# A change to a kernel

A Trainium2 kernel in raw Bass for eight cores. Each change is traced through the code before it is run; then its result is given, and at the end why.

## The inputs

From the reference program:

~~~python
D_MODEL = 1024
BATCH = 2
SEQ = 16384
DEPTH = 1
HEAD_DIM = 128
DIL_PAIRS = ((128, 1), (512, 4), (2048, 16))
A_HEADS_PER_GROUP = 2
A_HEADS = A_HEADS_PER_GROUP * len(DIL_PAIRS)
B_Q_HEADS = 4
B_KV_HEADS = 2
B_WINDOW = 128
M_HEADS = 4
N_MEM = 256
D_FF = 2816
ROPE_THETA = 10000.0
BLOCK = 128
EPS = 1e-6
NEG_INF = -1e30
A_WIDTH = A_HEADS * HEAD_DIM
A_OUT = A_HEADS_PER_GROUP * HEAD_DIM
B_WIDTH = B_Q_HEADS * HEAD_DIM
B_KV_WIDTH = B_KV_HEADS * HEAD_DIM
M_WIDTH = M_HEADS * HEAD_DIM
D_IN = 3 * A_WIDTH + B_WIDTH + 2 * B_KV_WIDTH + M_WIDTH
IN_SPLITS = tuple(np.cumsum([A_WIDTH, A_WIDTH, A_WIDTH, B_WIDTH, B_KV_WIDTH, B_KV_WIDTH]).tolist())
kernel_name = "hybrid_dilated_swa_sink_memory_macaron"
def setup_inputs(seed: int = 0) -> dict:
    key = jax.random.key(seed)
    ks = jax.random.split(key, 24)
    f = jnp.float32
    def w(k, shape, fan_in):
        return jax.random.normal(k, (DEPTH,) + shape, f) * fan_in ** -0.5
    def gain(k):
        return 1.0 + 0.1 * jax.random.normal(k, (DEPTH, D_MODEL), f)
    return {
        "x": jax.random.normal(ks[0], (BATCH, SEQ, D_MODEL), f),
        "mem": jax.random.normal(ks[1], (BATCH, N_MEM, D_MODEL), f),
        "ffn1_norm_pre": gain(ks[2]),
        "ffn1_w_in": w(ks[3], (D_MODEL, 2 * D_FF), D_MODEL),
        "ffn1_w_out": w(ks[4], (D_FF, D_MODEL), D_FF),
        "ffn1_norm_post": gain(ks[5]),
        "mix_norm_pre": gain(ks[6]),
        "w_in": w(ks[7], (D_MODEL, D_IN), D_MODEL),
        "sinks": 0.5 * jax.random.normal(ks[8], (DEPTH, B_Q_HEADS), f),
        "mem_norm": gain(ks[9]),
        "w_mem_kv": w(ks[10], (D_MODEL, 2 * M_WIDTH), D_MODEL),
        "w_gate": w(ks[11], (D_MODEL, 3 * D_MODEL), D_MODEL),
        "b_gate": 0.01 * jax.random.normal(ks[12], (DEPTH, 3 * D_MODEL), f),
        "w_o_a": w(ks[13], (A_OUT, D_MODEL), A_OUT),
        "w_o_b": w(ks[14], (B_WIDTH, D_MODEL), B_WIDTH),
        "w_o_m": w(ks[15], (M_WIDTH, D_MODEL), M_WIDTH),
        "w_out": w(ks[16], (D_MODEL, D_MODEL), D_MODEL),
        "mix_norm_post": gain(ks[17]),
        "ffn2_norm_pre": gain(ks[18]),
        "ffn2_w_in": w(ks[19], (D_MODEL, 2 * D_FF), D_MODEL),
        "ffn2_w_out": w(ks[20], (D_FF, D_MODEL), D_FF),
        "ffn2_norm_post": gain(ks[21]),
    }
~~~

## The kernel

This version passes the check below. Parts that the changes do not touch are left out, as marked.

~~~python
import contextlib
import numpy as np
import concourse.bass as bass
import concourse.mybir as mybir
from concourse.bass_utils import run_bass_kernel_spmd
F32 = mybir.dt.float32
BF16 = mybir.dt.bfloat16
ALU = mybir.AluOpType
AF = mybir.ActivationFunctionType
D = 1024
DFF = 2816
NF = 22
TT = 512
NHALO = 4
NOWN = 8
NTILE = NHALO + NOWN
NTOK = NTILE * TT
# ... lines 18 to 72 left out
def kv_uses(i, full):
    s = [("av0", ("v", i, 1, 3))] if full else []
    s += [("av1", ("v", i, 2, 3))]
    s += [("bv", ("v", i, 3, 3)), ("ak0", ("proj", i, "k1", 1))] if full else []
    s += [("ak1", ("proj", i, "k2", 1))]
    s += [("bk", ("proj", i, "k3", 1))] if full else []
    return s
def piece_uses():
# ... lines 81 to 83 left out
    for i in range(NHALO, NTILE):
        s += kv_uses(i, True)
        s += [("aq0", ("proj", i, "q", 3)), ("aq1", ("proj", i, "q", 5)), ("bq", ("proj", i, "q", 9)), ("mq", ("proj", i, "q", 13))]
        if i + 1 < NTILE:
            s += ffn_uses(1, (i + 1,))
        before = ffn_uses(2, (i - 1,)) if i > NHALO else []
# ... lines 90 to 106 left out
    def tick(self, event, by=1):
        self.now += by
        self.at[event] = self.now
        return self.sem, by
class Queue:
# ... lines 112 to 114 left out
    def wait_ge(self, signal, event):
        if signal.counted is None:
            return
        value = signal.counted[event]
        if self.passed.get(signal, 0) < value:
            self.e.wait_ge(signal.sem, value)
            self.passed[signal] = value
def carve(base, lo, dt, chunks, width=TT):
    size = chunks * width * (4 if dt == F32 else 2)
    ap = base[:, lo // 2:(lo + size) // 2]
    if dt == F32:
        ap = ap.bitcast(F32)
    return ap.rearrange("p (c t) -> p c t", t=width)
class Memory:
    def __init__(self, nc, st):
# ... lines 130 to 137 left out
        self.csd = nc.dram_tensor("cs", [NTILE, 128, 2 * TT], F32, kind="ExternalInput").ap()
# ... lines 139 to 152 left out
        self.masks = sb("masks_sb", [128, NMASK], BF16)
        self.gains = sb("gains_sb", [128, 7, 8], F32)
        self.ghalf = sb("ghalf_sb", [128, 2, 8], F32)
        self.bgate = sb("bgate_sb", [128, 24], F32)
        self.esink = sb("esink_sb", [128, 4], F32)
        self.hb = sb("hb_sb", [128, 1], F32)
        U = [sb("U%d" % k, [128, 8, TT], F32) for k in range(2)]
        self.R = sb("R", [128, 4, TT], F32)
        self.XN = [sb("XN%d" % k, [128, 8, TT], BF16) for k in range(3)]
        self.acc = {k: sb("acc" + k, [128, TT], F32) for k in "ms"}
        self.sq = {k: sb("sq" + k, [128, 2, TT], BF16) for k in "ms"}
        self.rstd = {k: sb("rstd_" + k, [128, TT], F32) for k in "pq"}
        self.mkT = sb("mkT", [128, 4, 256], BF16)
        self.mv = sb("mv", [128, 2, 4, 129], BF16)
        self.rden = sb("rden", [128, 2, 4], F32)
        self.wslot = [sb("wslot%d" % s, [128, SLOT], BF16) for s in range(NSLOT)]
        self.sg = sb("sg", [128, 2, TT], F32)
        self.Pb = sb("Pb", [128, 4, TT], BF16)
        self.ra = sb("ra", [128, 2, TT], F32)
        hid = sb("hid", [128, NF * TT], BF16)
        att = sb("att", [128, 16 * TT], BF16)
        ring = sb("ring", [128, 19466], BF16)
        pair = st.enter_context(nc.psum_tensor("ps67", [128, 2, TT], F32))
        self.ps = [st.enter_context(nc.psum_tensor("ps%d" % k, [128, TT], F32))[:] for k in range(6)] + [pair[:, 0, :], pair[:, 1, :]]
        self.pair = pair[:]
        self.hid = [carve(hid, 0, BF16, NF), carve(ring, 16384, BF16, NF)]
        self.merged, self.th, self.gacc, self.gtmp = [], [], [], []
        for base in (hid, ring):
            self.merged.append(carve(base, 0, BF16, 8))
            self.th.append(carve(base, 8192, F32, 3))
# ... lines 183 to 189 stand in the diff
        self.memn = carve(att, 8192, BF16, 8, 256)
        self.U = [U[0][:], U[1][:], carve(att, 0, F32, 8)]
        self.cst = {"A": self.sg[:], "B": self.Pb[:].rearrange("p c t -> p (c t)").bitcast(F32).rearrange("p (c t) -> p c t", t=TT)}
        self.K, self.V = {}, {}
        for s in range(5):
            self.K[2, s] = carve(ring, 4096 * s, BF16, 2)
            self.V[2, s] = carve(ring, 4096 * s + 2048, BF16, 4, 256)
        for s in range(2):
            self.K[1, s] = carve(ring, 20480 + 4096 * s, BF16, 2)
            self.V[1, s] = carve(ring, 20480 + 4096 * s + 2048, BF16, 4, 256)
        for g, lo in ((0, 28672), (3, 33792)):
            w = VW[g]
            self.K[g, 0] = carve(ring, lo, BF16, 2)
            self.K[g, "p"] = carve(ring, lo + 2048, BF16, 2, 128)
            self.V[g, 0] = carve(ring, lo + 2560, BF16, 4, 2 * w)
            self.V[g, "p"] = carve(ring, lo + 2560 + 16 * w, BF16, 1, 2 * w)
    def piece_f32(self, nm):
        used = self.used[nm]
        return self.wf[128 * self.offs[nm]:128 * (self.offs[nm] + used)].rearrange("(p n) -> p n", n=used)
    def piece_bf16(self, nm):
        return self.wsc[self.pid[nm]][:, 0:self.used[nm]]
VW = {0: 128, 1: 128, 2: 128, 3: 129}
STRIDED = {0: False, 1: True, 2: True, 3: False}
LOOK = 2
LAG = 2
QHEADS = (("aq0", 512, 4, True), ("aq1", 256, 2, True), ("bq", 512, 4, True), ("mq", 512, 4, False))
MAIN = (0, 1, 2, 3, 6, 7)
MAIN_FFN = (0, 1, 2, 3)
AUX = (4, 5)
U_MIX, U_X, U_HALO = 0, 1, 2
# ... lines 220 to 224 left out
def in_blocks(ap):
    return ap.rearrange("p (c n) -> p n c", c=4)
# ... lines 227 to 250 left out
class Walk:
# ... lines 252 to 260 left out
    def next_bank(self):
        b = self.main_pool[self.banks_taken % len(self.main_pool)]
        self.banks_taken += 1
        return b
    def next_aux(self):
        return AUX[self.rotate("aux", 2)[1]]
    def rotate(self, what, n):
        k = self.turn.get(what, 0)
        self.turn[what] = k + 1
        return k, k % n
# ... lines 271 to 277 left out
    def piece_loads(self, upto):
        pass
    def piece_begins(self, k):
        pass
    def cast_background(self):
        pass
# ... lines 284 to 289 left out
    def run_phase(self, main, sides=(), cast=None):
        pace = [[g, rates, 0.0] for g, rates in sides]
        for label in main:
            self.casts_due += (cast or {}).get(label, 0.0)
# ... lines 294 to 301 left out
    def drain(self, g):
        for _ in g:
            pass
    def schedule(self):
# ... lines 306 to 309 left out
        self.run_phase(self.ffn(1, [0, 1], [0, 1], second), [(third, {"in6": 2, "in7": 1, "in8": 1, "in9": 1, "in10": 1, "out": 1})],
                       cast={"out": 0.15})
# ... lines 312 to 316 left out
        self.run_phase(self.ffn(1, [2], [2]), [(post, {"in": 1.6, "out": 1.6})], cast={"in": 0.14, "out": 0.14})
# ... lines 318 to 323 left out
        self.run_phase(self.ffn(1, [3], [0]), [(post, {"in": 1.25, "out": 1.25})], cast={"in": 0.14, "out": 0.14})
# ... lines 325 to 329 left out
        self.run_phase(self.ffn(1, [4], [1]), [(post, {"in": 1.25, "out": 1.25})], cast={"in": 0.14, "out": 0.14})
# ... lines 331 to 340 left out
        for i in range(NHALO, NTILE - 1):
# ... lines 342 to 348 left out
            if own:
                sides.append((mixed, {"in": 0.75, "out": 0.65}))
            self.run_phase(self.ffn(1, [i + 1], [U_X]), sides, cast={"in": 0.15, "out": 0.15} if first else {"in": 0.25, "out": 0.25})
            post = self.post_steps("post1", i + 1, U_X, (i + 1) % 3)
            if own:
                self.drain(mixed)
                self.run_phase(self.ffn(2, [i - 1], [U_MIX]), [(att, {"in": 0.7, "out": 0.6}), (post, {"in": 0.75, "out": 0.65})], cast={"in": 0.2})
# ... lines 356 to 362 left out
            if i + 2 < NTILE:
                pre = self.pre_steps("pre1", i + 2, U_X, (i + 2) % 3)
                if own:
                    self.load_x(i + 2, U_X, "kept")
                    sides.append((pre, {"gate": 0.5, "wout": 1}))
# ... lines 368 to 371 left out
            self.run_phase(self.merge(i), sides, cast={"gate": 0.12, "wout": 0.12})
# ... lines 373 to 401 left out
    def finish(self):
        pass
    def start_loads(self):
        pass
    def const_loads(self):
        pass
    def value_ones(self):
        pass
    def load_x(self, i, u, after):
        pass
    def load_cs(self, i, which):
        pass
    def load_mem(self):
        pass
    def store_y(self, i, u):
        pass
    def save_prev(self, i, g):
        pass
# ... lines 420 to 422 left out
    def ffn_up(self, w, ts, second=None):
        for j in range(11):
            wt = self.next_piece("f%d_in%d" % (w, j))
            for t, i in enumerate(ts):
                if second is not None and t == 1 and j == 0:
                    self.drain(second)
                for half in range(2):
                    f = 2 * j + half
                    bg, bu = self.next_bank(), self.next_bank()
                    self.ffn_in(w, i, t, f, wt, bg, bu, self.rotate("silu", 2)[1])
                    if second is not None and j == 0 and t == 0:
# ... lines 434 to 436 left out
    def ffn_down(self, w, ts, us):
        for o in range(8):
            wt = self.next_piece("f%d_out%d" % (w, o))
            for t, i in enumerate(ts):
                b = self.next_bank()
                yield from self.ffn_out(w, i, t, o, wt, b, us[t])
    def ffn_in(self, w, i, t, f, wt, bg, bu, k):
        pass
# ... lines 445 to 447 left out
    def add_square(self, which, norm, c):
        pass
    def split_sum(self, which, norm):
        pass
    def sum_products(self, which, norm, b, ncols):
        pass
    def stat_fin(self, which, norm, b, ncols):
        pass
    def statistics(self, which, norm, ncols=TT):
# ... lines 457 to 465 left out
    def post_steps(self, norm, i, u, xn):
# ... lines 467 to 470 left out
        for c in range(8):
# ... lines 472 to 474 left out
            if xn is not None:
                self.post_square(norm, i, u, c - 1)
            yield
        if xn is not None:
# ... lines 479 to 484 left out
        after = (NEXT_NORM[norm], i)
# ... lines 486 to 495 left out
    def late_square(self, norm, i, u, c):
        pass
# ... lines 498 to 502 left out
    def residual(self, norm, i, r):
        pass
    def keep(self, norm, i, u):
        pass
    def post_chunk(self, norm, i, u, c):
        pass
    def square_chunk(self, norm, u, c, after, ncols):
        pass
    def pre_steps(self, norm, i, u, xn, ncols=TT):
# ... lines 512 to 517 left out
    def norm_steps(self, norm, i, u, xn, ncols=TT):
# ... lines 519 to 522 left out
    def norm_chunk(self, norm, i, u, xn, c, ncols):
        pass
    def kv_proj(self, i, cst, groups, flush=True):
        full = len(groups) > 1
        if full:
            w = self.next_piece("av0")
            for g in (0, 1):
                yield from self.proj_v(i, w, 512, 256 * g, g)
        w = self.next_piece("av1")
        yield from self.proj_v(i, w, 256, 0, 2)
        if full:
            w = self.next_piece("bv")
            yield from self.proj_v(i, w, 256, 0, 3)
            w = self.next_piece("ak0")
            for hd in range(4):
                g, hh = hd // 2, hd % 2
                self.proj_fm(i, w, 512, hd * 128, cst, self.m.K[g, kslot(g, i)][:, hh, :], ("k%d" % g, hh), STRIDED[g])
                yield "qk"
        w = self.next_piece("ak1")
        for hh in range(2):
            self.proj_fm(i, w, 256, hh * 128, cst, self.m.K[2, kslot(2, i)][:, hh, :], ("k2", hh), True)
            yield "qk"
        if full:
            w = self.next_piece("bk")
            for hh in range(2):
                self.proj_fm(i, w, 256, hh * 128, cst, self.m.K[3, 0][:, hh, :], ("k3", hh), False)
                yield "qk"
        if flush:
            self.rope_flush()
            yield "qk"
    def proj_v(self, i, w, ncols, col0, g):
        for tb in range(4):
            self.proj_v_block(i, w, ncols, col0, g, tb, self.next_bank())
            yield "v"
    rope_waiting = None
# ... lines 558 to 575 stand in the diff
    def project(self, i):
        yield from self.kv_proj(i, "A", (0, 1, 2, 3), flush=False)
        at = 0
        for nm, ncols, nh, rope in QHEADS:
            w = self.next_piece(nm)
            for hd in range(nh):
                self.proj_fm(i, w, ncols, hd * 128, "A" if rope else None, self.m.qT[:, at, :], ("q", at), 2 <= at < 6)
                at += 1
                yield "qk"
    def merge(self, i):
        for o in range(8):
            w = self.next_piece("go%d" % o)
            for br in range(3):
                bg, bp = self.next_bank(), self.next_bank()
                self.gate(i, br, o, w, bg, bp, self.rotate("th", 3)[1], o % 2)
                yield "gate"
        for mm in range(2):
            w = self.next_piece("wout%d" % mm)
            for o4 in range(4):
                self.mix_out(i, 4 * mm + o4, w, self.next_bank())
                yield "wout"
    def gate(self, i, br, o, w, bg, bp, k, k2):
        pass
    def mix_out(self, i, o, w, b):
        pass
    def attention(self, i):
        flat = []
        for name, h, n in attention_groups():
            for u in range(n):
                flat.append((name, h, u, u == 0, u == n - 1))
        staged, late = [], []
        def values():
# ... lines 608 to 614 left out
            if last:
                t = self.rotate("otm", 2)[1] if name in "bm" else None
                self.head_end(i, name, h, t)
                if name in "bm":
                    late.append([LAG, (name, h, t)])
            return last
        for idx, (name, h, u, first, last) in enumerate(flat):
            b = self.next_aux()
            k = self.rotate("P", 4)[1]
# ... lines 624 to 626 left out
            staged.append((name, h, u, first, last, k))
# ... lines 628 to 640 left out
    def score_unit(self, i, name, h, u, b, k):
        pass
    def mask_unit(self, i, name, h, u, first, last, k):
        pass
    def value_unit(self, i, name, h, u, k, first, last):
        pass
    def head_end(self, i, name, h, t):
        pass
    def transposes(self, i, name, h, t, b):
        pass
    def mem_main(self):
        w = self.next_piece("mem0")
        for h in range(4):
            self.mem_key(h, w, self.next_bank())
            yield "mem"
        w = self.next_piece("mem1")
        for tb in range(2):
            self.mem_value(tb, w, self.next_bank())
            yield "mem"
    def mem_key(self, h, w, b):
        pass
    def mem_value(self, tb, w, b):
        pass
class TensorProgram(Walk):
    def __init__(self, queue, mem, sig):
        super().__init__(queue, mem, sig)
        self.emptied = {}
    def piece_begins(self, k):
        self.q.wait_ge((self.s.first if k < NDIRECT else self.s.slot)[k % NSLOT], ("piece", k))
    def bank_empty(self, b):
        if b in self.emptied:
            self.q.wait_ge(*self.emptied[b])
    def sum_products(self, which, norm, b, ncols):
        q, m, s = self.q, self.m, self.s
        self.bank_empty(b)
        q.wait_ge(s.dve, "ones_s")
        q.wait_ge(s.dve, ("split", which, norm))
        q.e.matmul(m.ps[b][:, 0:ncols], lhsT=m.ones_s[:], rhs=m.sq[which][:, 1, 0:ncols], start=True, stop=False)
        q.e.matmul(m.ps[b][:, 0:ncols], lhsT=m.ones_s[:], rhs=m.sq[which][:, 0, 0:ncols], start=False, stop=True) \
            .then_inc(*s.pe.tick(("sum", which, norm)))
        self.emptied[b] = (s.act, ("ln", norm))
    def ffn_in(self, w, i, t, f, wt, bg, bu, k):
        q, m, s = self.q, self.m, self.s
        wg = wt[:, 0:2048].rearrange("p (c n) -> p c n", n=256)
        wu = wt[:, 2048:4096].rearrange("p (c n) -> p c n", n=256)
        half = f % 2
        xn = m.XN[i % 3]
        self.bank_empty(bg)
        for c in range(8):
            q.wait_ge(s.dve, ("xn", "pre%d" % w, i, c))
            ins = q.e.matmul(m.ps[bg], lhsT=wg[:, c, half * 128:(half + 1) * 128], rhs=xn[:, c, :], start=(c == 0), stop=(c == 7))
        ins.then_inc(*s.pe.tick(("gate_up", w, i, f)))
        self.emptied[bg] = (s.dve, ("gated_up", w, i, f))
        self.bank_empty(bu)
        for c in range(8):
            ins = q.e.matmul(m.ps[bu], lhsT=wu[:, c, half * 128:(half + 1) * 128], rhs=xn[:, c, :], start=(c == 0), stop=(c == 7))
        ins.then_inc(*s.pe.tick(("up", w, i, f)))
        self.emptied[bu] = (s.dve, ("hid", w, i, f))
    def ffn_out(self, w, i, t, o, wt, b, u):
        q, m, s = self.q, self.m, self.s
        wo = wt[:, 0:NF * 128].rearrange("p (c n) -> p c n", n=128)
        self.bank_empty(b)
        for f in range(NF):
            q.wait_ge(s.dve, ("hid", w, i, f))
            ins = q.e.matmul(m.ps[b], lhsT=wo[:, f, :], rhs=m.hid[t][:, f, :], start=(f == 0), stop=(f == NF - 1))
            if f == 10:
                yield "out"
# ... lines 708 to 722 stand in the diff
        self.bank_empty(b)
        for c in range(8):
            q.wait_ge(s.dve, ("xn", "mix", i, c))
            x = m.XN[i % 3][:, c, :]
            x = x.rearrange("p (n c) -> p c n", c=4)[:, tb] if STRIDED[g] else block(x, tb)
            ins = q.e.matmul(m.ps[b][:, 0:256], lhsT=x, rhs=wv[:, c, col0:col0 + 256], start=(c == 0), stop=(c == 7))
        ins.then_inc(*s.pe.tick(("v", i, g, tb)))
        self.emptied[b] = (s.act if tb % 2 == 0 else s.dve, ("value", i, g, tb))
    def score_unit(self, i, name, h, u, b, k):
        q, m, s = self.q, self.m, self.s
        g, row = unit_of(name, u)
        at = q_at(name, h, g)
        self.bank_empty(b)
        if g == "m":
            q.wait_ge(s.act, ("cast", i, "q", at))
            q.wait_ge(s.act, ("mkT", 3))
            ins = q.e.matmul(m.ps[b], lhsT=m.mkT[:, h, 128 * u:128 * (u + 1)], rhs=m.qT[:, at, :], start=True, stop=True)
        else:
            slots, blocks, _, _ = band_rows(i, g)[row]
            kvh = h // 2 if g == 3 else h
            q.wait_ge(s.pool, ("roped", i, "q", at))
            q.wait_ge(s.pool, ("roped", i, "k%d" % g, kvh))
            if "p" in slots:
                q.wait_ge(s.dve, ("prev", i - 1, g))
            for a in range(4):
                kT = m.K[g, slots[a]][:, kvh, :]
                kT = kT if slots[a] == "p" else block(kT, blocks[a])
                ins = q.e.matmul(block(m.ps[b], a), lhsT=kT, rhs=block(m.qT[:, at, :], a), start=(a == 0), stop=(a == 3))
        ins.then_inc(*s.pe.tick(("score", i, name, h, u)))
        self.emptied[b] = (s.act, ("P", i, name, h, u))
    def value_unit(self, i, name, h, u, k, first, last):
# ... lines 754 to 756 left out
        if first:
            self.bank_empty(nb)
            self.bank_empty(db)
# ... lines 760 to 780 left out
        if last:
            if name == "a12":
                self.emptied[nb], self.emptied[db] = (s.act, ("ra", i, h, 0)), (s.act, ("ra", i, h, 1))
            elif name == "a0":
                self.emptied[nb], self.emptied[db] = (s.dve, ("numerator", i, h)), (s.dve, ("denominator", i, h))
            else:
                self.emptied[nb] = self.emptied[db] = (s.dve, ("otm", i, name, h))
    def transposes(self, i, name, h, t, b):
        q, m, s = self.q, self.m, self.s
        self.bank_empty(b)
# ... lines 791 to 795 left out
        self.emptied[b] = (s.act, ("oT", i, name, h))
    def gate(self, i, br, o, w, bg, bp, k, k2):
# ... lines 798 to 801 left out
        self.bank_empty(bg)
# ... lines 803 to 805 left out
        self.emptied[bg] = (s.act, ("tanh", i, o, br))
        self.bank_empty(bp)
        for kc in range(nk):
            q.wait_ge(s.dve if br == 0 else s.act, ("oT", i, name, kc))
            ins = q.e.matmul(m.ps[bp], lhsT=wo[:, kc, :], rhs=m.qT[:, o_at(name, kc), :], start=(kc == 0), stop=(kc == nk - 1))
        ins.then_inc(*s.pe.tick(("branch", i, o, br)))
        self.emptied[bp] = (s.dve, ("gated", i, o, br))
    def mix_out(self, i, o, w, b):
        q, m, s = self.q, self.m, self.s
        wv = w[:, 0:4096].rearrange("p (c n) -> p c n", n=512)
        self.bank_empty(b)
        for c in range(8):
            q.wait_ge(s.dve, ("merged", i, c))
            ins = q.e.matmul(m.ps[b], lhsT=wv[:, c, (o % 4) * 128:(o % 4 + 1) * 128], rhs=m.merged[is_last(i)][:, c, :], start=(c == 0), stop=(c == 7))
        ins.then_inc(*s.pe.tick(("wout", i, o)))
        self.emptied[b] = (s.act, ("mixed", i, o))
    def mem_key(self, h, w, b):
        q, m, s = self.q, self.m, self.s
        wv = w[:, 0:4096].rearrange("p (c n) -> p c n", n=512)
        self.bank_empty(b)
        for c in range(8):
            q.wait_ge(s.dve, ("xn", "mem", 0, c))
            ins = q.e.matmul(m.ps[b][:, 0:256], lhsT=wv[:, c, h * 128:(h + 1) * 128], rhs=m.memn[:, c, :], start=(c == 0), stop=(c == 7))
        ins.then_inc(*s.pe.tick(("mk", h)))
        self.emptied[b] = (s.act, ("mkT", h))
    def mem_value(self, tb, w, b):
        q, m, s = self.q, self.m, self.s
        wv = w[:, 0:4096].rearrange("p (c n) -> p c n", n=512)
        self.bank_empty(b)
        for c in range(8):
            ins = q.e.matmul(m.ps[b], lhsT=m.memn[:, c, tb * 128:(tb + 1) * 128], rhs=wv[:, c, :], start=(c == 0), stop=(c == 7))
        ins.then_inc(*s.pe.tick(("mv", tb)))
        self.emptied[b] = (s.dve, ("mv", tb))
class ScalarProgram(Walk):
# ... lines 840 to 846 stand in the diff
        if c == 0:
            if before is not None:
                q.wait_ge(s.dve, ("split", which, before))
            out = m.acc[which][:, 0:ncols]
        else:
            if c <= 2:
                if before is not None:
                    q.wait_ge(s.pe, ("sum", which, before))
            else:
                q.wait_ge(s.dve, ("added", which, norm, c - 2))
            out = m.sq[which][:, (c - 1) % 2, 0:ncols]
        if c == 7:
            self.norms[which] = norm
        q.e.activation(out=out, in_=src, func=AF.Square, scale=scale).then_inc(*s.act.tick(("square", which, norm, c)))
    scaled = {"p": None, "q": None}
    def stat_fin(self, which, norm, b, ncols):
        q, m, s = self.q, self.m, self.s
        r = "p" if which == "m" else "q"
        q.wait_ge(s.pe, ("sum", which, norm))
        if self.scaled[r] is not None:
            q.wait_ge(s.dve, self.scaled[r])
        self.scaled = {**self.scaled, r: ("xn" if r == "q" else "x", *norm, 7)}
        rstd = m.rstd[r][:, 0:ncols]
        q.e.activation(out=rstd, in_=m.ps[b][:, 0:ncols], func=AF.Ln, bias=EPS, scale=1.0).then_inc(*s.act.tick(("ln", norm)))
        q.wait_ge(s.act, ("ln", norm))
        q.e.activation(out=rstd, in_=rstd, func=AF.Exp, scale=-0.5).then_inc(*s.act.tick(("rstd", norm)))
    def square_chunk(self, norm, u, c, after, ncols):
        q, m, s = self.q, self.m, self.s
        if after is not None:
            q.wait_ge(s.dve, after)
# ... lines 877 to 880 left out
        src = m.memx[:, c, :] if norm[0] == "mem" else m.U[u][:, c, :]
        self.square("s", norm, c, src, ncols)
    def late_square(self, norm, i, u, c):
        q, m, s = self.q, self.m, self.s
        q.wait_ge(s.act, ("F", 1, i, c))
        self.square("m", (norm, i), c, m.U[u][:, c, :])
    def ffn_in(self, w, i, t, f, wt, bg, bu, k):
        q, m, s = self.q, self.m, self.s
        n = len(self.tanhs)
        q.wait_ge(s.pe, ("gate_up", w, i, f))
        if n >= 2:
            q.wait_ge(s.dve, ("hid", *self.tanhs[n - 2]))
        if w == 1 and f == 0:
            self.rotated_free(i)
        elif w == 2 and i == NTILE - 2 and f == 0:
            self.rotated_free(NTILE)
        self.tanhs.append((w, i, f))
        q.e.activation(out=m.sg[:, k, :], in_=m.ps[bg], func=AF.Tanh, scale=0.5).then_inc(*s.act.tick(("tanh", w, i, f)))
    def rotated_free(self, i):
        if i == 3:
            self.q.wait_ge(self.s.dve, ("rope_sin", 0, "k2", 1))
        elif i > 4:
            self.q.wait_ge(self.s.dve, ("rope_sin", i - 1, "q", 9))
    def ffn_out(self, w, i, t, o, wt, b, u):
        q, m, s = self.q, self.m, self.s
        yield "out"
        q.wait_ge(s.pe, ("down", w, i, o))
        if t == 0:
            self.square("m", ("post%d" % w, i), o, m.ps[b])
        if w == 2:
# ... lines 911 to 928 stand in the diff
            return
        q.wait_ge(s.pe, ("v", i, g, tb))
        if g in (0, 3) and i > 3:
            q.wait_ge(s.dve, ("prev", i - 1, g))
        if g == 3 and i == 3:
            q.wait_ge(s.dve, "value_ones")
        out, src = m.V[g, kslot(g, i)][:, tb, :], m.ps[b][:, 0:256]
        if VW[g] != 128:
            out = out.rearrange("p (h d) -> p h d", h=2)[:, :, 0:128]
            src = src.rearrange("p (h d) -> p h d", h=2)
        q.e.copy(out=out, in_=src).then_inc(*s.act.tick(("value", i, g, tb)))
    def score_unit(self, i, name, h, u, b, k):
        q, m, s = self.q, self.m, self.s
        g, row = unit_of(name, u)
        n = len(self.units)
        q.wait_ge(s.pe, ("score", i, name, h, u))
        if n >= 4:
            q.wait_ge(s.pe, ("pv", *self.units[n - 4]))
        self.units.append((i, name, h, u))
        halo = (False,) * 4 if g == "m" else band_rows(i, g)[row][3]
        n_halo = 128 * sum(halo)
        if n_halo:
            ins = q.e.activation(out=m.Pb[:, k, 0:n_halo], in_=m.ps[b][:, 0:n_halo], func=AF.Exp, bias=m.hb[:, 0:1], scale=SCALE)
        if n_halo < TT:
            ins = q.e.activation(out=m.Pb[:, k, n_halo:TT], in_=m.ps[b][:, n_halo:TT], func=AF.Exp, scale=SCALE)
        ins.then_inc(*s.act.tick(("P", i, name, h, u)))
    def head_end(self, i, name, h, t):
        q, m, s = self.q, self.m, self.s
        if name != "a12":
            return
# ... lines 959 to 961 left out
        for k in range(2):
            q.e.copy(out=m.ra[:, k, :].rearrange("p (n c) -> p c n", c=4), in_=m.ps[6 + k].rearrange("p (c n) -> p c n", c=4)) \
                .then_inc(*s.act.tick(("ra", i, h, k)))
    def transposes(self, i, name, h, t, b):
        q, m, s = self.q, self.m, self.s
        q.wait_ge(s.pe, ("turned", i, name, h))
        q.e.copy(out=m.qT[:, o_at(name, h), :], in_=m.ps[b]).then_inc(*s.act.tick(("oT", i, name, h)))
    def gate(self, i, br, o, w, bg, bp, k, k2):
        q, m, s = self.q, self.m, self.s
        n = len(self.gates)
        q.wait_ge(s.pe, ("gate", i, o, br))
        if n >= 3:
            q.wait_ge(s.dve, ("gated", *self.gates[n - 3]))
        self.gates.append((i, o, br))
# ... lines 976 to 991 left out
    def mem_key(self, h, w, b):
        q, m, s = self.q, self.m, self.s
        q.wait_ge(s.pe, ("mk", h))
        q.e.copy(out=m.mkT[:, h, :], in_=m.ps[b][:, 0:256]).then_inc(*s.act.tick(("mkT", h)))
# ... lines 996 to 1000 left out
class VectorProgram(Walk):
# ... lines 1002 to 1008 left out
    def const_loads(self):
        q, m, s = self.q, self.m, self.s
        q.wait_ge(s.const["gains"], "landed")
        q.e.tensor_scalar(out=m.ghalf[:, 0, :], in0=m.gains[:, 1, :], scalar1=0.5, scalar2=None, op0=ALU.mult)
        q.e.tensor_scalar(out=m.ghalf[:, 1, :], in0=m.gains[:, 5, :], scalar1=0.5, scalar2=None, op0=ALU.mult).then_inc(*s.dve.tick("ghalf"))
        q.wait_ge(s.const["bgate"], "landed")
        q.e.tensor_scalar(out=m.bgate[:], in0=m.bgate[:], scalar1=0.5, scalar2=None, op0=ALU.mult).then_inc(*s.dve.tick("bhalf"))
# ... lines 1016 to 1039 left out
    def post_chunk(self, norm, i, u, c):
# ... lines 1041 to 1046 left out
        q.e.scalar_tensor_tensor(out=f, in0=f, scalar=gain[:, c:c + 1], in1=m.rstd["p"][:], op0=ALU.mult, op1=ALU.mult) \
            .then_inc(*s.dve.tick(("scaled", norm, i, c)))
        q.wait_ge(s.dve, ("scaled", norm, i, c))
        slot = self.rotate("residual", 4)[1] // 2
        q.wait_ge(s.r[slot], (norm, i, c // 2))
        q.e.tensor_tensor(out=f, in0=f, in1=m.R[:, 2 * slot + c % 2, :], op=ALU.add).then_inc(*s.dve.tick(("x", norm, i, c)))
    def norm_chunk(self, norm, i, u, xn, c, ncols):
# ... lines 1054 to 1056 left out
        q.wait_ge(s.act, ("rstd", (norm, i)))
        q.wait_ge(s.const["gains"], "landed")
        if c == 0:
            self.xn_free(norm, i)
        if norm in ("mix", "pre2"):
            q.wait_ge(s.dve, ("x", "post1" if norm == "mix" else "postmix", i, c))
        q.e.scalar_tensor_tensor(out=out[:, c, :], in0=src[:, c, :], scalar=m.gains[:, gi, c:c + 1],
                                 in1=m.rstd["q"][:, 0:ncols], op0=ALU.mult, op1=ALU.mult).then_inc(*s.dve.tick(("xn", norm, i, c)))
    def xn_free(self, norm, i):
        q, s = self.q, self.s
        if norm == "mix":
            q.wait_ge(s.pe, ("up", 1, i, 21))
        elif norm == "pre2":
            q.wait_ge(s.pe, ("branch", i, 7, 2))
        elif norm == "pre1" and i >= 3:
            q.wait_ge(s.pe, ("proj", i - 3, "k3" if i == 6 else "k2", 1) if i < 7 else ("up", 2, i - 3, 21))
    def ffn_in(self, w, i, t, f, wt, bg, bu, k):
        q, m, s = self.q, self.m, self.s
        if w == 1 and i >= 3 and f == 4:
            q.wait_ge(s.pool, ("roped", i - 2, "k2", 1) if i < 5 else ("roped", i - 1, "q", 9))
        elif w == 2 and i == NTILE - 2 and f == 4:
            q.wait_ge(s.pool, ("roped", i + 1, "q", 9))
        q.wait_ge(s.act, ("tanh", w, i, f))
        q.e.scalar_tensor_tensor(out=m.sg[:, k, :], in0=m.sg[:, k, :], scalar=1.0, in1=m.ps[bg], op0=ALU.add, op1=ALU.mult) \
            .then_inc(*s.dve.tick(("gated_up", w, i, f)))
        q.wait_ge(s.dve, ("gated_up", w, i, f))
        q.wait_ge(s.pe, ("up", w, i, f))
        q.e.scalar_tensor_tensor(out=m.hid[t][:, f, :], in0=m.sg[:, k, :], scalar=0.5, in1=m.ps[bu], op0=ALU.mult, op1=ALU.mult) \
            .then_inc(*s.dve.tick(("hid", w, i, f)))
    def ffn_out(self, w, i, t, o, wt, b, u):
        yield "out"
# ... lines 1088 to 1105 stand in the diff
            return
        q.wait_ge(s.pe, ("v", i, g, tb))
        if g in (0, 3) and i > 3:
            q.wait_ge(s.dve, ("prev", i - 1, g))
        out, src = m.V[g, kslot(g, i)][:, tb, :], m.ps[b][:, 0:256]
        if VW[g] != 128:
            out = out.rearrange("p (h d) -> p h d", h=2)[:, :, 0:128]
            src = src.rearrange("p (h d) -> p h d", h=2)
        q.e.tensor_copy(out=out, in_=src).then_inc(*s.dve.tick(("value", i, g, tb)))
    def save_prev(self, i, g):
        q, m, s = self.q, self.m, self.s
        if i >= NHALO:
            q.wait_ge(s.pe, ("pv", i, "m", 3, 1))
        q.wait_ge(s.pool, ("roped", i, "k%d" % g, 1))
        q.wait_ge(s.dve, ("value", i, g, 3))
        q.e.tensor_copy(out=m.K[g, "p"][:], in_=m.K[g, 0][:, :, 384:512])
        q.e.tensor_copy(out=m.V[g, "p"][:, 0, :], in_=m.V[g, 0][:, 3, :]).then_inc(*s.dve.tick(("prev", i, g)))
    def mask_unit(self, i, name, h, u, first, last, k):
        q, m, s = self.q, self.m, self.s
        g, row = unit_of(name, u)
        if g == "m":
            return
        mo = band_rows(i, g)[row][2]
        q.wait_ge(s.const["masks"], "landed")
        q.wait_ge(s.act, ("P", i, name, h, u))
        p = m.Pb[:, k, :].rearrange("p (a n) -> p a n", a=4)
        q.e.tensor_tensor(out=p, in0=p, in1=m.masks[:, mo:mo + 128].unsqueeze(1).to_broadcast([128, 4, 128]), op=ALU.min) \
            .then_inc(*s.dve.tick(("masked", i, name, h, u)))
    def head_end(self, i, name, h, t):
        q, m, s = self.q, self.m, self.s
# ... lines 1136 to 1138 left out
        if name == "a0":
# ... lines 1140 to 1148 left out
            q.e.tensor_tensor(out=m.qT[:, o_at(name, h), :], in0=m.ra[:, 0, :], in1=den, op=ALU.mult).then_inc(*s.dve.tick(("oT", i, "a0", h)))
# ... lines 1150 to 1154 left out
        self.otms.append((i, name, h))
# ... lines 1156 to 1165 left out
        q.e.tensor_tensor(out=m.otm[:, t, :].rearrange("p (k b d) -> p k b d", k=2, b=2), in0=v[:, :, :, 0:128],
                          in1=r.unsqueeze(3).to_broadcast([128, 2, 2, 128]), op=ALU.mult).then_inc(*s.dve.tick(("otm", i, name, h)))
    def gate(self, i, br, o, w, bg, bp, k, k2):
# ... lines 1169 to 1173 left out
        if br == 0:
            if o >= 2:
                q.wait_ge(s.dve, ("merged", i, o - 2))
            q.e.scalar_tensor_tensor(out=acc, in0=m.th[is_last(i)][:, k, :], scalar=1.0, in1=m.ps[bp], op0=ALU.add, op1=ALU.mult).then_inc(*s.dve.tick(("gated", i, o, 0)))
# ... lines 1178 to 1180 left out
        q.e.scalar_tensor_tensor(out=tmp, in0=m.th[is_last(i)][:, k, :], scalar=1.0, in1=m.ps[bp], op0=ALU.add, op1=ALU.mult).then_inc(*s.dve.tick(("gated", i, o, br)))
# ... lines 1182 to 1193 left out
class PoolProgram(Walk):
    def __init__(self, queue, mem, sig):
# ... lines 1196 to 1199 left out
        self.cast = 0
# ... lines 1201 to 1206 left out
        self.q.wait_ge(self.s.x[1][1], ("x", 1))
    def piece_loads(self, upto):
        q, m, s = self.q, self.m, self.s
        while self.pieces_begun <= min(upto, NDIRECT - 1):
            k = self.pieces_begun
            nm = self.pieces[k][0]
            if k >= NSLOT:
                q.wait_ge(s.pe, self.pieces[k - NSLOT][1])
                q.wait_ge(s.back[k % NSLOT], ("back", k - NSLOT))
            q.e.dma_start(out=m.wslot[k % NSLOT][:, 0:m.used[nm]], in_=m.piece_f32(nm)).then_inc(*s.first[k % NSLOT].tick(("piece", k), 16))
            self.pieces_begun += 1
    def const_loads(self):
        q, m, s = self.q, self.m, self.s
        q.wait_ge(s.pe, self.pace)
        q.e.dma_start(out=m.masks[:], in_=m.masksd).then_inc(*s.const["masks"].tick("landed", 16))
        q.e.dma_start(out=m.rperm[:], in_=m.rpermd).then_inc(*s.const["rperm"].tick("landed", 16))
    def cast_background(self):
        q, m, s = self.q, self.m, self.s
        k = self.cast
        if k >= len(self.background):
            return
        nm = self.background[k]
        if k >= 2:
            q.wait_ge(s.cast[k % 2], self.background[k - 2])
        q.wait_ge(s.pe, self.pace)
        q.e.dma_start(out=m.piece_bf16(nm), in_=m.piece_f32(nm)).then_inc(*s.cast[k % 2].tick(nm, 16))
        self.cast += 1
    def ffn_in(self, w, i, t, f, wt, bg, bu, k):
        self.pace = ("up", w, i, f)
    def ffn_out(self, w, i, t, o, wt, b, u):
# ... lines 1237 to 1249 stand in the diff
        t0, t1 = m.rt[:, 2 * k3, :], m.rt[:, 2 * k3 + 1, :]
        if len(dst.shape) == 3:
            t0, t1 = t0.rearrange("p (n c) -> p n c", c=4), t1.rearrange("p (n c) -> p n c", c=4)
        q.e.tensor_tensor(out=dst, in0=t0, in1=t1, op=ALU.add).then_inc(*s.pool.tick(("roped", i, *head)))
def cast_order(pieces):
    direct = [nm for nm, _ in pieces[:NDIRECT]]
    return list(dict.fromkeys(nm for nm, _ in pieces if nm not in direct))
class SyncProgram(Walk):
    def __init__(self, queue, mem, sig):
        super().__init__(queue, mem, sig)
        self.pieces_begun = NDIRECT
        self.cast_turn = {nm: k % 2 for k, nm in enumerate(cast_order(self.pieces))}
        self.residuals = []
    def start_loads(self):
        q, m, s = self.q, self.m, self.s
        self.load_x(0, 0, None)
        q.e.dma_start(out=m.gains[:], in_=m.gainsd).then_inc(*s.const["gains"].tick("landed", 16))
        self.load_x(1, 1, None)
        q.e.dma_start(out=m.esink[:], in_=m.sinksd.partition_broadcast(128)).then_inc(*s.const["esink"].tick("landed", 16))
        q.e.dma_start(out=m.bgate[:], in_=m.bgated).then_inc(*s.const["bgate"].tick("landed", 16))
        q.e.dma_start(out=m.hb[:], in_=m.hbd).then_inc(*s.const["hb"].tick("landed", 16))
    def load_x(self, i, u, after):
        q, m, s = self.q, self.m, self.s
        for h in range(2):
            if after == "kept":
                q.wait_ge(s.dve, ("xn", "mix", i - 1, 7))
                q.wait_ge(s.kept["post1"][h], i - 1)
            elif after is not None:
                q.wait_ge(s.dve, after)
            q.e.dma_start(out=m.U[u][:, 4 * h:4 * h + 4, :].rearrange("p c t -> p (c t)"), in_=m.xT[i][:, 2048 * h:2048 * h + 2048]) \
                .then_inc(*s.x[u][h].tick(("x", i), 16))
    def residual(self, norm, i, r):
# ... lines 1282 to 1286 left out
        self.residuals.append((norm, i, r))
# ... lines 1288 to 1300 left out
    def load_cs(self, i, which):
        q, m, s = self.q, self.m, self.s
        if i == 0:
            q.wait_ge(s.dve, ("hid", 1, 2, 21))
        elif i in (2, 3):
            q.wait_ge(s.dve, ("rope_sin", i - 1, "k2", 1))
        elif i == 4:
            q.wait_ge(s.dve, ("hid", 1, 4, 21))
        elif i > 4:
            q.wait_ge(s.dve, ("hid", 2, i - 2, 21) if i > 5 else ("hid", 1, 5, 21))
        q.e.dma_start(out=m.cst[which].rearrange("p c t -> p (c t)"), in_=m.csd[i]).then_inc(*s.cs[which].tick(("cs", i), 16))
# ... lines 1312 to 1327 left out
    def piece_loads(self, upto):
        q, m, s = self.q, self.m, self.s
        while self.pieces_begun <= min(upto, len(self.pieces) - 1):
# ... lines 1331 to 1335 left out
            if nm in self.cast_turn:
                q.wait_ge(s.cast[self.cast_turn[nm]], nm)
# ... lines 1338 to 1345 left out
class Signals:
    def __init__(self, nc, st, counted):
        self.every = []
        def signal(name):
            sig = Signal(st.enter_context(nc.semaphore(name)), None if counted is None else counted[len(self.every)])
            self.every.append(sig)
# ... lines 1352 to 1362 left out
        self.cs = {k: signal("cs%s_landed" % k) for k in "AB"}
# ... lines 1364 to 1366 left out
        self.cast = [signal("weights_cast%d" % k) for k in range(2)]
# ... lines 1368 to 1406 left out
def flat_weights(w):
    ptab = piece_table()
    out = []
    for nm, parts in ptab.items():
# ... lines 1411 to 1415 left out
        out.append(img.reshape(-1))
    return np.concatenate(out)
_CACHE = {}
def make_in_maps(inputs):
# ... lines 1420 to 1430 left out
    for c in range(8):
# ... lines 1432 to 1443 left out
        cs = np.empty((128, 2, NTOK), np.float32)
        cs[0:64, 0] = cos
        cs[64:128, 0] = cos
        cs[0:64, 1] = -sin
        cs[64:128, 1] = sin
# ... lines 1449 to 1451 left out
        cs = np.ascontiguousarray(cs.reshape(128, 2, NTILE, TT).transpose(2, 0, 1, 3)).reshape(NTILE, 128, 2 * TT)
        mt = np.ascontiguousarray(mem[b].T.reshape(8, 128, 256).transpose(1, 0, 2)).reshape(128, 8 * 256)
        m.update(xT=xt, cs=cs, hb=hbv, memT=mt, masks=masks, rperm=rp, gains=gains,
                 bgate=bg, sinks=sinks)
        in_maps.append(m)
# ... lines 1457 to 1469 left out
~~~

## The check

Each version is built for the chip and then run in the instruction-level simulator with its race detector on. The run must end, and the outputs must be finite and agree with the reference within bounds. A version can fail by a data race, a semaphore race, a deadlock, NaN or inf, wrong values, a read of memory that it has not written, or a refusal by the build. The simulator fills memory that was never written with NaN and refuses most reads of bytes that still belong to an earlier tile.

## Change 1, to the kernel above

~~~diff
--- before.py
+++ after.py
@@ -183,7 +183,6 @@
             self.gacc.append(carve(base, 14336, F32, 2))
             self.gtmp.append(carve(base, 18432, F32, 2))
         self.rt = carve(hid, 4096, F32, 6)
-        self.xb = carve(hid, 16384, F32, 2)
         self.qT = carve(att, 0, BF16, 14)
         self.otm = carve(att, 14336, BF16, 2)
         self.memx = carve(att, 0, F32, 8, 256)
@@ -558,18 +557,18 @@
     def proj_fm(self, i, w, ncols, col0, cst, dst, head, strided):
         rope = cst is not None
         b = self.next_bank()
-        k = self.rotate("rope", 2)[1] if rope else None
-        self.proj_head(i, w, ncols, col0, b, k, dst, head)
+        b2 = self.next_bank() if rope else None
+        self.proj_head(i, w, ncols, col0, b, b2, dst, head)
         self.rope_flush()
         if rope:
-            self.rope_waiting = (i, b, k, in_blocks(dst) if strided else dst, cst, head)
+            self.rope_waiting = (i, b, b2, in_blocks(dst) if strided else dst, cst, head)
     def rope_flush(self):
         if self.rope_waiting is not None:
             held, self.rope_waiting = self.rope_waiting, None
             self.rope_head(*held)
-    def proj_head(self, i, w, ncols, col0, b, k, dst, head):
-        pass
-    def rope_head(self, i, b, k, dst, cst, head):
+    def proj_head(self, i, w, ncols, col0, b, b2, dst, head):
+        pass
+    def rope_head(self, i, b, b2, dst, cst, head):
         pass
     def proj_v_block(self, i, w, ncols, col0, g, tb, b):
         pass
@@ -708,15 +707,20 @@
         ins.then_inc(*s.pe.tick(("down", w, i, o)))
         self.emptied[b] = (s.act, ("F", w, i, o))
         yield "out"
-    def proj_head(self, i, w, ncols, col0, b, k, dst, head):
+    def proj_head(self, i, w, ncols, col0, b, b2, dst, head):
         q, m, s = self.q, self.m, self.s
         wv = w[:, 0:8 * ncols].rearrange("p (c n) -> p c n", n=ncols)
         self.bank_empty(b)
+        if b2 is not None:
+            self.bank_empty(b2)
         for c in range(8):
             q.wait_ge(s.dve, ("xn", "mix", i, c))
             ins = q.e.matmul(m.ps[b], lhsT=wv[:, c, col0:col0 + 128], rhs=m.XN[i % 3][:, c, :], start=(c == 0), stop=(c == 7))
         ins.then_inc(*s.pe.tick(("proj", i, *head)))
-        self.emptied[b] = (s.act, ("cast", i, *head)) if k is None else (s.dve, ("rope_cos", i, *head))
+        if b2 is None:
+            self.emptied[b] = (s.act, ("cast", i, *head))
+        else:
+            self.emptied[b], self.emptied[b2] = (s.dve, ("rope_cos", i, *head)), (s.dve, ("rope_sin", i, *head))
     def proj_v_block(self, i, w, ncols, col0, g, tb, b):
         q, m, s = self.q, self.m, self.s
         wv = w[:, 0:8 * ncols].rearrange("p (c n) -> p c n", n=ncols)
@@ -840,7 +844,7 @@
     def __init__(self, queue, mem, sig):
         super().__init__(queue, mem, sig)
         self.norms = {"m": None, "s": None}
-        self.tanhs, self.gates, self.casts, self.units = [], [], [], []
+        self.tanhs, self.gates, self.units = [], [], []
     def square(self, which, norm, c, src, ncols=TT, scale=1.0):
         q, m, s = self.q, self.m, self.s
         before = self.norms[which]
@@ -911,18 +915,14 @@
             q.wait_ge(s.kept["postmix"][o // 4], i)
         q.e.copy(out=m.U[u][:, o, :], in_=m.ps[b]).then_inc(*s.act.tick(("F", w, i, o)))
         yield "out"
-    def proj_head(self, i, w, ncols, col0, b, k, dst, head):
+    def proj_head(self, i, w, ncols, col0, b, b2, dst, head):
         q, m, s = self.q, self.m, self.s
         q.wait_ge(s.pe, ("proj", i, *head))
-        if k is None:
+        if b2 is None:
             q.e.copy(out=dst, in_=m.ps[b]).then_inc(*s.act.tick(("cast", i, *head)))
             return
-        n = len(self.casts)
-        if n >= 2:
-            q.wait_ge(s.dve, ("rope_sin", *self.casts[n - 2]))
-        self.casts.append((i, *head))
-        q.e.copy(out=m.xb[0:64, k, :], in_=m.ps[b][64:128, :])
-        q.e.copy(out=m.xb[64:128, k, :], in_=m.ps[b][0:64, :]).then_inc(*s.act.tick(("cast", i, *head)))
+        q.e.copy(out=m.ps[b2][0:64, :], in_=m.ps[b][64:128, :])
+        q.e.copy(out=m.ps[b2][64:128, :], in_=m.ps[b][0:64, :]).then_inc(*s.act.tick(("cast", i, *head)))
     def proj_v_block(self, i, w, ncols, col0, g, tb, b):
         q, m, s = self.q, self.m, self.s
         if tb % 2:
@@ -1088,18 +1088,19 @@
         if o > 0 and t == 0:
             self.add_square("m", ("post%d" % w, i), o - 1)
         yield "out"
-    def rope_head(self, i, b, k, dst, cst, head):
+    def rope_head(self, i, b, b2, dst, cst, head):
         q, m, s = self.q, self.m, self.s
         cs = m.cst[cst]
         n = len(self.ropes)
-        q.wait_ge(s.act, ("cast", i, *head))
+        q.wait_ge(s.pe, ("proj", i, *head))
         q.wait_ge(s.cs[cst], ("cs", i))
         if n >= 3:
             q.wait_ge(s.pool, ("roped", *self.ropes[n - 3]))
         self.ropes.append((i, *head))
         k3 = n % 3
         q.e.tensor_tensor(out=m.rt[:, 2 * k3, :], in0=m.ps[b], in1=cs[:, 0, :], op=ALU.mult).then_inc(*s.dve.tick(("rope_cos", i, *head)))
-        q.e.tensor_tensor(out=m.rt[:, 2 * k3 + 1, :], in0=m.xb[:, k, :], in1=cs[:, 1, :], op=ALU.mult).then_inc(*s.dve.tick(("rope_sin", i, *head)))
+        q.wait_ge(s.act, ("cast", i, *head))
+        q.e.tensor_tensor(out=m.rt[:, 2 * k3 + 1, :], in0=m.ps[b2], in1=cs[:, 1, :], op=ALU.mult).then_inc(*s.dve.tick(("rope_sin", i, *head)))
     def proj_v_block(self, i, w, ncols, col0, g, tb, b):
         q, m, s = self.q, self.m, self.s
         if tb % 2 == 0:
@@ -1237,13 +1238,13 @@
         yield "out"
         self.pace = ("down", w, i, o)
         yield "out"
-    def proj_head(self, i, w, ncols, col0, b, k, dst, head):
+    def proj_head(self, i, w, ncols, col0, b, b2, dst, head):
         self.pace = ("proj", i, *head)
     def gate(self, i, br, o, w, bg, bp, k, k2):
         self.pace = ("branch", i, o, br)
     def mix_out(self, i, o, w, b):
         self.pace = ("wout", i, o)
-    def rope_head(self, i, b, k, dst, cst, head):
+    def rope_head(self, i, b, b2, dst, cst, head):
         q, m, s = self.q, self.m, self.s
         q.wait_ge(s.dve, ("rope_sin", i, *head))
         k3 = self.rotate("rt", 3)[1]
~~~

### Trace

1. Hunks in order.
- Memory: `self.xb`, two F32 chunks in `hid` at 16384, is removed.
- Walk: `proj_fm` drops the slot k and takes a second main bank `b2` for heads with rope; signatures change.
- TensorProgram: `proj_head` waits for `b` and `b2` to be empty. `emptied[b]` stays on `rope_cos`, and `emptied[b2]` is `rope_sin`.
- ScalarProgram: `self.casts` is removed, with the wait on `rope_sin` of two casts earlier. The two half-swapping copies now write `m.ps[b2]`.
- VectorProgram: `rope_head` waits on `("proj", ...)` before the cosine product; the wait on `("cast", ...)` moves between the two products, and the sine product reads `m.ps[b2]`.
- PoolProgram: only signatures.

2. Are the new operands legal? ScalarE writes `m.ps[b2][0:64, :]` from `m.ps[b][64:128, :]`, all F32. The Trainium skill page on PSUM lets ScalarE read PSUM and write it with a 4-byte dtype. The old copies crossed the same partition halves. The sine product has one PSUM input (`m.ps[b2]`) and one SBUF input (`cs[:, 1, :]`), within the limit of one PSUM tensor input on VectorE. Width 512 F32 is 2048 bytes, exactly one bank. Legal.

3. Are all bytes of `b2` written before they are read? The copies fill partitions 0 to 63 and 64 to 127, all 512 columns. The second copy carries `("cast", i, *head)`, and VectorE executes `q.wait_ge(s.act, ("cast", i, *head))` before `rope_sin`. ScalarE is a strict FIFO queue and the increment sits on the second copy, so the sine read is covered. The has_written bits are not altered by the copies, and the next matmul into that bank begins with `start=(c == 0)`.

4. Is `b2` free when ScalarE writes it? ScalarE waits only on `("proj", i, *head)`. TensorE issued that projection after `self.bank_empty(b2)`, so the earlier user of `b2` has finished by then. The removed wait on `self.casts[n - 2]` guarded the two `xb` slots, which no longer exist. Closed by the bank wait in front of the matmul.

5. Can the extra bank wait form a cycle? With six banks in `MAIN` and two per rope head, head n waits on `rope_sin` of head n-3. VectorE emits `rope_head` of head n-3 after `proj_head` of n-2, and needs only `proj` and `cast` of n-3 and `roped` of older heads. None of these depends on head n. No cycle is seen here.

6. What reads bank `b` after the projection? Two engines do. ScalarE, after `q.wait_ge(s.pe, ("proj", i, *head))`, reads `m.ps[b][64:128, :]` and then `m.ps[b][0:64, :]`. VectorE, after its own `q.wait_ge(s.pe, ("proj", i, *head))`, reads all of `m.ps[b]` with `in1=cs[:, 0, :]`. In the old code VectorE waited on `cast` first, which put the VectorE read behind both ScalarE copies. That wait now stands behind `rope_cos`.
Does another wait order the pair? The remaining VectorE waits before `rope_cos` are `s.cs[cst]` and `roped` of head n-3, neither of which speaks of this head's cast. ScalarE waits on nothing from VectorE. So both may start from the same projection tick.
Take a middle head, q5: when TensorE ticks `("proj", i, "q", 5)`, ScalarE begins the copy and VectorE, once through `rope_sin` of q4, begins `rope_cos` on the same bank. VectorE reads all quadrants, so whichever half ScalarE reads is shared. The PSUM page of the Trainium skill states that ScalarE and VectorE on one bank and quadrant collide even when both only read.

7. Does `emptied[b] = (s.dve, ("rope_cos", i, *head))` still mean that every reader is done? Formerly `rope_cos` came after `cast`, so one event stood for both readers. Now `rope_cos` can finish while the ScalarE copies are still reading `b`.
For a following rope head that reuses an identical pair, TensorE waits on both `rope_cos` and `rope_sin` of head n-3 before the first matmul. `rope_sin` follows `cast`, so that case closes.

8. What of single-bank users after rope heads? Count at the end of `project`. q7 takes x0, x1; q8 takes x2, x3; q9 takes x4, x5, where x0 to x5 are the six banks in rotation. The `mq` heads have `rope` False, so `b2` is None and each takes one bank. mq0 takes x0 and TensorE waits only for `("rope_cos", i, "q", 7)`, counting no interleaved takes.
The earlier TensorE waits go no further: q9 waited on `rope_sin` of q6, which proves the cast of q6 only. So `cast` of q7 is not known to be finished when the mq0 matmul writes x0, while ScalarE may still read x0. The same holds for mq2 on x2 against q8. A start at another rotation offset renames the banks but leaves the distances. Side generators left out could add waits by chance, but no printed line ties mq0 to the cast of q7.

9. Remaining places. The `rt` slots remain guarded by `roped` of head n-3 in the unchanged wait, and PoolE reads them after `rope_sin`. Both products still follow the wait on `s.cs[cst]`. `rotated_free` and `load_cs` rest on `rope_sin`, which is the last read of the table for that head, since `rope_cos` precedes it in the same queue. `emptied` for mq heads stays on `cast`, which is their only reader. No other printed line uses `xb`. Nothing found here.

10. Weighing. The values would be right if every overlap were harmless, and no cycle or unwritten read appears. Two orders have been lost by moving one wait. ScalarE and VectorE access bank `b` together with nothing between them, from the first rope head on; later a single-bank matmul can overwrite `b` under the ScalarE copies. Both are unordered accesses to one PSUM bank. The first is met earliest, and the second is a read against a write that a race detector need not know bank rules to see. The forecast is a data race report at a rope head's projection bank.

Verdict before the run: it fails with a data race (chance of passing: 6 in 100).

### Result

The version failed with a data race.

~~~text
PsumBankConflict: PSUM bank conflict (core 0): DVE READ(ps67) and the earlier Activation READ(ps67) both use PSUM bank 0, partitions 0-31, and nothing orders them: the earlier instruction is Activation instruction #179 and engine DVE is only synchronized with Activation instructions through #177.
Prior Instruction I-21940 : ACT TensorCopy out=[dt.float32@ps67_set+66048:[[1024, 64], [1, 512]]] in=[dt.float32@ps67_set:[[1024, 64], [1, 512]]]  update:S[activations_done]++1
Current Instruction I-26995 : DVE TensorTensor out=[dt.float32@hid_set+1024:[[5632, 128], [1, 512]]] in=[dt.float32@ps67_set:[[1024, 128], [1, 512]], dt.float32@sg_set:[[1024, 128], [1, 512]]] op=AluOpType.mult  update:S[vector_done]++1
~~~

## Trying a fix

Step 6 found this: DVE `rope_cos` waits for `proj` only. The message shows its read of `ps67` bank 0 unordered after Activation instruction #179, the second half-copy, as DVE is synchronized through #177. Returning the `cast` wait ahead of `rope_cos` also closes steps 7 and 8.

~~~diff
--- before.py
+++ after.py
@@ -1093,5 +1093,5 @@
         cs = m.cst[cst]
         n = len(self.ropes)
-        q.wait_ge(s.pe, ("proj", i, *head))
+        q.wait_ge(s.act, ("cast", i, *head))
         q.wait_ge(s.cs[cst], ("cs", i))
         if n >= 3:
@@ -1100,5 +1100,4 @@
         k3 = n % 3
         q.e.tensor_tensor(out=m.rt[:, 2 * k3, :], in0=m.ps[b], in1=cs[:, 0, :], op=ALU.mult).then_inc(*s.dve.tick(("rope_cos", i, *head)))
-        q.wait_ge(s.act, ("cast", i, *head))
         q.e.tensor_tensor(out=m.rt[:, 2 * k3 + 1, :], in0=m.ps[b2], in1=cs[:, 1, :], op=ALU.mult).then_inc(*s.dve.tick(("rope_sin", i, *head)))
     def proj_v_block(self, i, w, ncols, col0, g, tb, b):
~~~

The `cast` tick sits on the second copy, so both copies finish before either product reads PSUM. `rope_cos` again stands for both readers of `b`, and `rope_sin` for `b2`. The PSUM copies and two-bank rotation stay. ScalarE `cast` needs only `proj`, so the moved wait adds no cycle. The remaining risk is likely a left-out side step that counted on the removed `xb` waits or on the old bank rotation. A pass is likely. Chance of passing: 88 in 100.

The patched version passed the check.

The run confirms that with the cast wait first the printed change passes the check; the patched version was not run on a chip. Besides `proj`, the failing `rope_cos` also waited for `s.cs[cst]` and, from the fourth rope head on, for `roped` of three heads earlier; neither orders it after this head's copies. The run does not test the bank reuse of step 8 alone, and the forecast's remark on a left-out side step was a guess. The patch cures the fault. It gives up the overlap of the cosine product with the two copies, and keeps the removal of `xb` and the second bank.

## Why change 1 failed

The deciding rule, from the Trainium skill's page on PSUM and from the check's own report, is that two engines may not use one bank and quadrant unordered, reads against reads included. Before the change, VectorE waited on `cast` ahead of the cosine product, which kept the two reads of bank b apart.

A chip would be harmed where the reads overlap: the page measured `PSUM_COLLISION` and wrong data for this pairing.

The trace in hindsight. The forecast was right. Step 6 decided it, with the pair of engines that the message names; its example head q5 was illustrative, while the reported pair has `m.ps[6]` as b, `m.ps[7]` as b2 and rt slot 0.

Two steps are false in a detail. Step 5 says that VectorE "needs only `proj` and `cast` of n-3 and `roped` of older heads", but `rope_head` also waits for the table with `q.wait_ge(s.cs[cst], ("cs", i))`, as step 6 notes. Step 9 says "`rotated_free` and `load_cs` rest on `rope_sin`": `load_cs` waits on `rope_sin` only for i 2 and 3, and on `hid` events for i 0, 4 and above.

Step 8's second fault holds on the printed lines: mq0 reuses q7's first bank after `rope_cos` alone. No run showed it, since the check stopped earlier. The patched version lacks it, because `rope_cos` follows `cast` there. Its bank distances assume no interleaved takes, whose lines are left out; the step says so.

To carry over. When a wait is moved later past an instruction that reads or writes a PSUM bank, check whether it was the only order against another engine's access to the same bank and quadrant, reads included, and whether the bank's release event still covers every reader.
